# A change to a kernel

A Trainium2 kernel in Tile for eight cores. Each change is traced through the code before it is run; then its result is given, and at the end why.

## The inputs

From the reference program:

~~~python
D_MODEL = 1024
BATCH = 1
SEQ = 1024
DEPTH = 1
N_META = 16
ROPE_THETA = 10000.0
EPS = 1e-6
BLOCK_Q = 128
MLA_HEADS = 8
MLA_Q_RANK = 256
MLA_KV_RANK = 128
MLA_NOPE_DIM = 64
MLA_ROPE_DIM = 32
MLA_QK_DIM = MLA_NOPE_DIM + MLA_ROPE_DIM
MLA_V_DIM = 64
DSA_HEADS = 8
DSA_HEAD_DIM = 64
IDX_HEADS = 8
IDX_DIM = 64
TOPK_MAX = 256
MIX_WIDTH = MLA_HEADS * MLA_V_DIM + DSA_HEADS * DSA_HEAD_DIM
IN_SIZES = (MLA_Q_RANK, MLA_KV_RANK, MLA_ROPE_DIM,
            DSA_HEADS * DSA_HEAD_DIM, DSA_HEADS * DSA_HEAD_DIM, DSA_HEADS * DSA_HEAD_DIM,
            IDX_HEADS * IDX_DIM, IDX_DIM, IDX_HEADS)
C_IN = sum(IN_SIZES)
D_FF_RAW = -(-8 * D_MODEL // 3)
D_FF = -(-D_FF_RAW // 256) * 256
kernel_name = 'hybrid_mla_dsa_meta_layer'
_drawn_inputs = setup_float32
def setup_float32(seed: int = 0) -> dict:
    key = jax.random.key(0)
    ks = jax.random.split(key, 16)
    f32 = jnp.float32
    def w(k, shape, fan_in):
        return jax.random.normal(k, shape, f32) * (fan_in ** -0.5)
    def g(k, shape):
        return 1.0 + 0.02 * jax.random.normal(k, shape, f32)
    return {
        'x': jax.random.normal(ks[0], (BATCH, SEQ, D_MODEL), f32),
        'meta_tokens': jax.random.normal(ks[1], (N_META, D_MODEL), f32),
        'attn_norm_g': g(ks[2], (DEPTH, D_MODEL)),
        'w_in': w(ks[3], (DEPTH, D_MODEL, C_IN), D_MODEL),
        'mla_q_norm_g': g(ks[4], (DEPTH, MLA_Q_RANK)),
        'w_uq': w(ks[5], (DEPTH, MLA_Q_RANK, MLA_HEADS * MLA_QK_DIM), MLA_Q_RANK),
        'mla_kv_norm_g': g(ks[6], (DEPTH, MLA_KV_RANK)),
        'w_ukv': w(ks[7], (DEPTH, MLA_KV_RANK, MLA_HEADS * (MLA_NOPE_DIM + MLA_V_DIM)), MLA_KV_RANK),
        'w_o': w(ks[8], (DEPTH, MIX_WIDTH, D_MODEL), MIX_WIDTH),
        'ffn_norm_g': g(ks[9], (DEPTH, D_MODEL)),
        'w_gate': w(ks[10], (DEPTH, D_MODEL, D_FF), D_MODEL),
        'w_up': w(ks[11], (DEPTH, D_MODEL, D_FF), D_MODEL),
        'w_down': w(ks[12], (DEPTH, D_FF, D_MODEL), D_FF),
        'final_norm_g': g(ks[13], (D_MODEL,)),
    }
def setup_float32(seed=0):
    import zlib
    import numpy as np
    out = dict(_drawn_inputs(seed))
    spreads = {}
    factors = {'attn_norm_g': 5.028,
     'mla_q_norm_g': 8.0,
     'mla_kv_norm_g': 8.0,
     'ffn_norm_g': 3.887,
     'final_norm_g': 2.744}
    for name, (base, spread) in spreads.items():
        noise = np.random.default_rng([zlib.crc32(name.encode()), seed]).standard_normal(out[name].shape)
        drawn = base * np.exp(spread * noise) if base else spread * noise
        out[name] = __import__('jax').numpy.asarray(drawn.astype(out[name].dtype))
    for name, factor in factors.items():
        out[name] = (out[name] * factor).astype(out[name].dtype)
    return out
def setup_inputs():
    return {k: jnp.asarray(v).astype(jnp.bfloat16) for k, v in setup_float32(0).items()}
~~~

## The kernel

This version passes the check below. Parts that the changes do not touch are left out, as marked.

~~~python
import ml_dtypes
import numpy as np
import concourse.bass as bass
from concourse import mybir
F32 = mybir.dt.float32
BF16 = mybir.dt.bfloat16
F16 = mybir.dt.float16
I32 = mybir.dt.int32
ALU = mybir.AluOpType
AF = mybir.ActivationFunctionType
AX = mybir.AxisListType
NEG = -1.0e30
EPS = 1e-6
NCORE = 8
NROUND = 7
def input_shard_spec():
    return {}
def _tables():
    def cs(pos, half):
        inv = np.power(np.float32(10000.0), -np.arange(half, dtype=np.float32) / np.float32(half)).astype(np.float32)
        ang = (pos.astype(np.float32)[:, None] * inv[None, :]).astype(np.float32).astype(np.float64)
        return np.cos(ang), np.sin(ang)
    def rows(pos):
        c, s = cs(pos, 32)
        c16, s16 = cs(pos, 16)
        return np.concatenate([c, c, -s, s, c16, c16, -s16, s16], axis=1)
    main = np.zeros((NCORE, 128, 256), np.float32)
    for c in range(NCORE):
        main[c, :, :192] = rows(16 + 8 * np.arange(128) + c)
        main[c, :, 192] = c
# ... lines 31 to 38 stand in the diff
    V, S, G, T, SY = nc.vector, nc.scalar, nc.gpsimd, nc.tensor, nc.sync
    x = ins["x"]
    w_in = ins["w_in"][0].rearrange("(k p) c -> p k c", p=128)
    tabs = _tables()
    t_main = nc.inline_tensor(tabs[0], name="tmain")
    t_meta = nc.inline_tensor(tabs[1], name="tmeta")
    t_eyeb = nc.inline_tensor(np.eye(128).astype(ml_dtypes.bfloat16), name="teyeb")
    t_eyeh = nc.inline_tensor(np.eye(128).astype(np.float16), name="teyeh")
    pid = SY.partition_id()
    with (
        tc.sbuf_pool(name="cst", bufs=1) as cst,
        tc.sbuf_pool(name="wt", bufs=1) as wt,
        tc.sbuf_pool(name="wk", bufs=1) as wk,
        tc.sbuf_pool(name="wk2", bufs=2) as wk2,
# ... lines 53 to 59 stand in the diff
        def f4(shape, dt=F32):
            return pf4.tile(shape, dt, name="f4", tag="f4")
        def f2(shape, dt=F32):
            return pf2.tile(shape, dt, name="f2", tag="f2")
        def b2(shape, dt=F16):
            return pb2.tile(shape, dt, name="b2", tag="b2")
        def W(shape):
            return pw.tile(shape, BF16, name="W", tag="W")
        def big(dt=F32, n=1024):
            return psb.tile([128, n], dt, name="big", tag="big")
        def sm(dt=F32, n=512):
            return pss.tile([128, n], dt, name="sm", tag="sm")
        def ac(dt=F32, n=512):
            return pss.tile([128, n], dt, name="ac", tag="ac")
        SYNC = mybir.DependencyInfo(mybir.DependencyClass.Sync, mybir.DependencyReason.DATA)
        def gate(dma, after):
            tc.add_manual_dep(dma.ins, after.ins.name, SYNC, reason="queue order")
# ... lines 77 to 83 stand in the diff
        w_ki = wt.tile([128, 8, 72], BF16, name="w_ki")
        w_qi = W([128, 8, 512])
        gkv = cst.tile([128, 128], BF16, name="gkv")
        gq = cst.tile([128, 256], BF16, name="gq")
        w_kvr = wt.tile([128, 8, 160], BF16, name="w_kvr")
        w_cqq = W([128, 3584])
        w_cq = w_cqq[:, 0:2048].rearrange("p (k c) -> p k c", k=8)
        w_uq = w_cqq[:, 2048:3584].rearrange("p (k c) -> p k c", k=2)
        w_ukv = wt.tile([128, 1024], BF16, name="w_ukv")
        SY.dma_start(out=xb[:], in_=x.rearrange("o (i c) d -> (o c) i d", c=8)[bass.ds(pid, 1), :, :].rearrange("o i d -> (o i) d"))
        SY.dma_start(out=w_ki[:], in_=w_in[:, :, 2464:2536])
        S.dma_start(out=eyeb[:], in_=t_eyeb[:, :])
        S.dma_start(out=g8[:], in_=ins["attn_norm_g"][0].rearrange("(k p) -> k p", p=128))
        S.dma_start(out=xmb[:], in_=ins["meta_tokens"][:, :])
        warm = cst.tile([128, 1], F32, name="warm")
        mhalf = cst.tile([128, 1], F32, name="mhalf")
        V.memset(mhalf[:], -0.5)
        S.activation(out=warm[:], in_=mhalf[:], func=AF.Square)
        SY.dma_start(out=tm[:], in_=t_main[bass.ds(pid, 1), :, :].rearrange("o i d -> (o i) d"))
        S.dma_start(out=eyeh[:], in_=t_eyeh[:, :])
        S.dma_start(out=tmm[:], in_=t_meta[:, :])
        SY.dma_start(out=w_qi[:], in_=w_in[:, :, 1952:2464])
        SY.dma_start(out=w_kvr[:], in_=w_in[:, :, 256:416])
        S.dma_start(out=gkv[:], in_=ins["mla_kv_norm_g"][0:1, :].to_broadcast([128, 128]))
        S.dma_start(out=gq[:], in_=ins["mla_q_norm_g"][0:1, :].to_broadcast([128, 256]))
        SY.dma_start(out=w_cq, in_=w_in[:, :, 0:256])
        w_ks, w_vs, w_qs = W([128, 8, 512]), W([128, 8, 512]), W([128, 8, 512])
        w_o = [W([128, 4, 1024]) for _ in range(2)]
        gf = cst.tile([128, 1024], BF16, name="gf")
        gfin = cst.tile([128, 1024], BF16, name="gfin")
        junk = wk.tile([128, 1040], BF16, name="junk")
        junk2 = wk.tile([128, 1040], BF16, name="junk2")
        def rstd(dst, ss, n, np_=128):
            V.tensor_scalar(out=dst, in0=ss, scalar1=1.0 / n, scalar2=EPS, op0=ALU.mult, op1=ALU.add)
            G.tensor_tensor(out=dst, in0=dst, in1=mhalf[0:np_, :], op=ALU.pow)
        st = cst.tile([128, 64], F32, name="st")
        stm = cst.tile([16, 16], F32, name="stm")
        uh = wk.tile([128, 8, 144], BF16, name="uh")
        ul = wk.tile([128, 8, 144], BF16, name="ul")
        uf = wk.tile([128, 8, 144], F16, name="uf")
# ... lines 124 to 134 stand in the diff
        ksM = cst.tile([128, 4, 16], F16, name="ksM")
        vsM = cst.tile([128, 512], BF16, name="vsM")
        kiL = wk.tile([128, 256], F16, name="kiL")
        kvL = wk.tile([128, 256], F16, name="kvL")
        krL = wk.tile([128, 128], F16, name="krL")
        ksL = wk.tile([128, 512], F16, name="ksL")
        vsL = wk.tile([128, 512], BF16, name="vsL")
        qiT = wk.tile([128, 8, 128], F16, name="qiT", tag="qi2")
        cqT = wk.tile([128, 2, 128], F16, name="cqT")
        qT = wk.tile([128, 4, 8, 32], F16, name="qT")
        qaT = wk.tile([128, 4, 8, 32], F16, name="qaT")
        qsT = wk.tile([128, 4, 4, 2, 32], F16, name="qsT")
        wukT = wk.tile([64, 8, 128], BF16, name="wukT", tag="wk2")
        score = wk.tile([128, 1040], F32, name="score")
# ... lines 149 to 155 stand in the diff
        ms.__enter__()
        def send(slot, dst, src, pat="R p f -> S p R f", **kw):
            cc.remote_dma_broadcast_einops(dst, src, remote_sem=cc.sems[slot], repeat=pat, **kw)
            trig = cc.last_trigger
            cc.wait_inc(cc.sems[slot], 16, acquire=[dst])
            return trig
        SHUF = "R (b j) f -> S (R j) b f"
        G.memset(onesf[:], 1.0)
        G.memset(kvL[:], 0.0)
        pg = ac(BF16, 1024)
        T.transpose(pg[:, 0:8], g8[:], eyeb[0:8, 0:8])
        V.tensor_copy(gT[:], pg[:, 0:8])
        tt = f4([128, 8, 128])
        pt = sm(BF16, 1024)
        for k in range(8):
            T.transpose(pt[:, k * 128:(k + 1) * 128], xb[:, k * 128:(k + 1) * 128], eyeb[:])
        ptv = pt[:].rearrange("p (k c) -> p k c", k=8)
        S.activation(out=junk[:, 0:1024], in_=xb[:], func=AF.Square, accum_out=st[:, 0:1])
        for hf in range(2):
            c = slice(hf * 4, hf * 4 + 4)
            V.tensor_tensor(out=tt[:, c], in0=ptv[:, c], in1=gT[:, c].unsqueeze(2).to_broadcast([128, 4, 128]), op=ALU.mult)
            S.copy(out=uh[:, c, 0:128], in_=tt[:, c])
        rstd(st[:, 1:2], st[:, 0:1], 1024)
        for hf in range(2):
            c = slice(hf * 4, hf * 4 + 4)
            V.tensor_tensor(out=ul[:, c, 0:128], in0=tt[:, c], in1=uh[:, c, 0:128], op=ALU.subtract)
        def scaled(src, r, n, lo):
            V.tensor_scalar(out=diag[0:n, 0:n], in0=eyeh[0:n, 0:n], scalar1=r, scalar2=None, op0=ALU.mult)
            pr = ac()
            T.matmul(pr[:, 0:n], lhsT=onesf[0:n, :], rhs=diag[0:n, 0:n], start=True, stop=True)
            V.tensor_tensor(out=uf[:, :, lo:lo + n], in0=src, in1=pr[:, 0:n].unsqueeze(1).to_broadcast([128, 8, n]), op=ALU.mult)
        def proj(ps, w, lo, hi, both=False, meta=False, ks=range(8)):
            m = slice(128, 144) if meta else slice(0, 128)
            us = [uh, ul] if both else [uf]
            for k in ks:
                for j, u in enumerate(us):
                    T.matmul(ps, lhsT=u[:, k, m], rhs=w[:, k, lo:hi], start=(k == 0 and j == 0), stop=(k == 7 and j == len(us) - 1))
        def rope(out, src, nh, d, r, np_=128, tab=None, off=0, eng=None, add=None):
            tab = tm if tab is None else tab
            eng = eng or V
# ... lines 196 to 204 left out
            def mul(o_, i_, t_):
                if r is None:
                    eng.tensor_tensor(out=o_, in0=i_, in1=t_, op=ALU.mult)
                else:
                    eng.scalar_tensor_tensor(out=o_, in0=i_, scalar=r, in1=t_, op0=ALU.mult, op1=ALU.mult)
# ... lines 210 to 213 left out
        def ki_rows(ps, np_, meta, tab):
            rr = (stm if meta else st)[0:np_, 1:2]
            r = wk2.tile([128, 64], F32, name="kir")
            rope(r[0:np_, :].unsqueeze(1), ps[0:np_, 0:64].unsqueeze(1), 1, 64, rr, np_, tab)
            d = wk2.tile([128, 4, 64], F16, name="kid")
            rb = r[0:np_, :].unsqueeze(1).to_broadcast([np_, 2, 64])
            V.tensor_copy(d[0:np_, 0:2, :], rb)
            V.tensor_tensor(out=d[0:np_, 2:4, :], in0=rb, in1=d[0:np_, 0:2, :], op=ALU.subtract)
            return d
        def ki_T(d, np_, dst):
            p2 = sm(F16, 1024)
            dv = d[0:np_].rearrange("p a b -> p (a b)")
            for j in range(2):
                T.transpose(p2[:, j * np_:(j + 1) * np_], dv[:, j * 128:(j + 1) * 128], eyeh[0:np_, 0:np_])
            S.copy(out=dst, in_=p2[:, 0:2 * np_])
        def kv_rows(ps, np_, meta, dr, tab, so=2):
            ss = (stm if meta else st)
            S.activation(out=junk[0:np_, 0:128], in_=ps[0:np_, 0:128], func=AF.Square, accum_out=ss[0:np_, so:so + 1])
            r = wk2.tile([128, 32], F16, name="krr")
            rope(r[0:np_, :].unsqueeze(1), ps[0:np_, 128:160].unsqueeze(1), 1, 32, None, np_, tab, 128)
            rstd(ss[0:np_, so + 1:so + 2], ss[0:np_, so:so + 1], 128, np_)
            V.scalar_tensor_tensor(out=dr[0:np_, :], in0=ps[0:np_, 0:128], scalar=ss[0:np_, so + 1:so + 2], in1=gkv[0:np_, :], op0=ALU.mult, op1=ALU.mult)
            return r
        def kv_T(r, np_, dt, dr):
            p2 = sm(F16, 1024)
            T.transpose(p2[:, 0:np_], dr[0:np_, :], eyeh[0:np_, 0:np_])
            T.transpose(p2[64:96, 128:128 + np_], r[0:np_, :], eyeh[0:np_, 0:np_])
            S.copy(out=dt[:, 0:np_], in_=p2[:, 0:np_])
            S.copy(out=dt[64:96, 128:128 + np_], in_=p2[64:96, 128:128 + np_])
        def qi_rows(pq):
            qr = f2([128, 4, 64])
            rope(qr[:], pq[:, 0:256].rearrange("p (n d) -> p n d", n=4), 4, 64, st[:, 1:2])
            qd = b2([128, 4, 128])
            S.copy(out=qd[:, :, 0:64], in_=qr[:])
            V.tensor_tensor(out=qd[:, :, 64:128], in0=qr[:], in1=qd[:, :, 0:64], op=ALU.subtract)
            return qd
        def qi_T(qd, hf):
            p2 = ac(F16, 1024)
# ... lines 252 to 285 stand in the diff
        G.memset(qT[96:128], 0.0)
        def KB(t, c0):
            return t[:, :, c0:c0 + 128].rearrange("p r (b j) -> p b r j", j=16)
        KIv = [KB(KI, 0), KB(KI, 128)]
        def idx_mm(h):
            pb = big()
            for half in range(2):
                for t in range(2):
                    T.matmul(pb[:, half * 512:(half + 1) * 512], lhsT=qiT[:, h, :], rhs=KIv[t][:, half * 4:half * 4 + 4], start=(t == 0), stop=(t == 1))
            return pb
        def idx_acc(h, pb):
            rl = f4([128, 1024])
            S.activation(out=rl[:], in_=pb[:], func=AF.Relu)
            if h == 0:
                V.tensor_scalar(out=score[:, 0:1024], in0=rl[:], scalar1=st[:, 8:9], scalar2=None, op0=ALU.mult)
            else:
# ... lines 302 to 416 stand in the diff
            row = []
            for g in range(4):
                n = 256 * (g + 1)
                t = wk.tile([128, n + 128], BF16, name=f"P{par}{g}")
                G.memset(t[:, n + 16:n + 128], 0.0)
                row.append(t)
            Pb.append(row)
        G.memset(qsT[:], 0.0)
        G.memset(vsM[:], 0.0)
        sm_t = cst.tile([128, 128], F32, name="smt")
        oT = wk.tile([128, 8, 128], BF16, name="oT", tag="qi2")
        oc = wk.tile([128, 8, 128], BF16, name="oc", tag="wk2")
        dmask = cst.tile([128, 1040], BF16, name="dmask")
        KVa, KVr = KB(KV, 0), KB(KV, 128)
        KSv = [KB(KS, 128 * a) for a in range(4)]
        def chunks(g):
            return [(0, 2 * g + 2)] if g < 2 else [(0, 4), (4, 2 * g + 2)]
        def mla_q(hg, g):
            return (t[:, g, 4 * hg:4 * hg + 4, :].rearrange("p h q -> p (h q)") for t in (qaT, qT))
        def mla_s(ps, hg, g):
# ... lines 437 to 453 left out
        def mla_o(t):
            hg, g = t["hg"], t["g"]
            p2 = sm(BF16, 1024)
# ... lines 457 to 477 left out
        def dsa_o(t):
            hg, g = t["hg"], t["g"]
            p2 = sm(BF16, 1024)
# ... lines 481 to 546 left out
        def topk_begin():
            V.tensor_reduce(out=A, in_=score[:], axis=AX.X, op=ALU.max, apply_absolute_value=True)
            V.tensor_scalar(out=A, in0=A, scalar1=1.0001, scalar2=1e-20, op0=ALU.mult, op1=ALU.add)
            V.tensor_scalar(out=st[:, 17:18], in0=A, scalar1=2.0, scalar2=None, op0=ALU.mult)
            V.tensor_scalar(out=stp[:], in0=tm[:, 200:232], scalar1=A, scalar2=None, op0=ALU.mult)
            V.scalar_tensor_tensor(out=score[:, 0:1024], in0=score[:, 0:1024], scalar=st[:, 17:18], in1=mask[:], op0=ALU.add, op1=ALU.add)
            V.tensor_scalar(out=score[:, 1024:1040], in0=score[:, 1024:1040], scalar1=st[:, 17:18], scalar2=None, op0=ALU.add)
            V.tensor_copy(tv[:, 0:1], A)
            topk_trials(0)
# ... lines 556 to 558 left out
        def topk_count(n):
            V.tensor_scalar(out=junk[:], in0=score[:], scalar1=tv[:, 1:2], scalar2=None, op0=ALU.is_ge, op1=ALU.add, accum_out=cn[:, 2 * n:2 * n + 1])
            S.activation(out=junk2[:], in_=score[:], func=AF.Sign, bias=tv[:, 2:3], accum_out=cn[:, 2 * n + 1:2 * n + 2])
        def topk_step(n):
            c1, c2 = cn[:, 2 * n:2 * n + 1], cn[:, 2 * n + 1:2 * n + 2]
            V.tensor_scalar(out=c1, in0=c1, scalar1=255.5, scalar2=None, op0=ALU.is_ge)
            V.tensor_scalar(out=c2, in0=c2, scalar1=511.0 - 1040.0, scalar2=c1, op0=ALU.is_ge, op1=ALU.add)
            V.scalar_tensor_tensor(out=tv[:, 0:1], in0=c2, scalar=stp[:, n:n + 1], in1=tv[:, 0:1], op0=ALU.mult, op1=ALU.add)
            if n + 1 < NROUND:
                topk_trials(n + 1)
            else:
                V.tensor_tensor(out=tv[:, 3:4], in0=tv[:, 0:1], in1=stp[:, n:n + 1], op=ALU.add)
                V.scalar_tensor_tensor(out=tv[:, 2:3], in0=stp[:, n:n + 1], scalar=-1.0, in1=tv[:, 0:1], op0=ALU.mult, op1=ALU.subtract)
        def topk_finish():
            S.activation(out=junk2[:], in_=score[:], func=AF.Sign, bias=tv[:, 2:3], accum_out=tv[:, 4:5])
            cand = pf4.tile([128, 1040], F32, name="f4", tag="f4")
            V.scalar_tensor_tensor(out=cand[:], in0=score[:], scalar=tv[:, 3:4], in1=score[:], op0=ALU.is_lt, op1=ALU.mult)
            v8 = cst.tile([128, 8], F32, name="v8")
            V.max(out=v8[:], in_=cand[:])
            V.tensor_scalar(out=tv[:, 5:6], in0=tv[:, 4:5], scalar1=-0.5, scalar2=256.0 - 520.0, op0=ALU.mult, op1=ALU.add)
            V.tensor_scalar(out=tv[:, 5:6], in0=tv[:, 5:6], scalar1=8.0, scalar2=0.5, op0=ALU.min, op1=ALU.add)
            o8 = cst.tile([128, 8], F32, name="o8")
            V.tensor_scalar(out=o8[:], in0=tm[:, 240:248], scalar1=tv[:, 5:6], scalar2=None, op0=ALU.is_le)
            V.scalar_tensor_tensor(out=o8[:, 0:7], in0=o8[:, 1:8], scalar=-1.0, in1=o8[:, 0:7], op0=ALU.mult, op1=ALU.add)
# ... lines 583 to 632 stand in the diff
            s_max(t)
            s_exp(t)
        for i in range(8):
# ... lines 636 to 654 stand in the diff
        s_O(tiles[7])
        po = ac()
        for a in range(4):
            for b in range(2):
                h = 2 * a + b
                T.matmul(po[64 * b:64 * b + 64, a * 128:(a + 1) * 128], lhsT=w_ukv[:, h * 128 + 64:h * 128 + 128], rhs=oc[:, h, :], start=True, stop=True)
        S.copy(out=oT[:, 0:4, :].rearrange("p a b -> p (a b)"), in_=po[:])
        h1 = f4([128, 1024])
        def out_proj(k0):
            ph = big()
            for half in range(2):
                for k in range(k0, k0 + 4):
                    T.matmul(ph[:, half * 512:half * 512 + 512], lhsT=oT[:, k, :], rhs=w_o[k // 4][:, k % 4, half * 512:half * 512 + 512], start=(k == k0), stop=(k == k0 + 3))
            V.tensor_tensor(out=h1[:], in0=ph[:], in1=xb[:] if k0 == 0 else h1[:], op=ALU.add)
        meta3(1)
# ... lines 670 to 686 left out
                out_proj(0)
        s_O(tiles[15])
        cc_cm.__exit__(None, None, None)
        def rows_T(rows, dst):
            p2 = sm(BF16, 1024)
            for k in range(8):
                T.transpose(p2[:, k * 128:(k + 1) * 128], rows[:, k * 128:(k + 1) * 128], eyeb[:])
            S.copy(out=dst[:].rearrange("p a b -> p (a b)"), in_=p2[:])
        out_proj(4)
        S.activation(out=junk[:, 0:1024], in_=h1[:], func=AF.Square, accum_out=st[:, 20:21])
        rstd(st[:, 21:22], st[:, 20:21], 1024)
        u2 = b2([128, 1024], BF16)
        V.scalar_tensor_tensor(out=u2[:], in0=h1[:], scalar=st[:, 21:22], in1=gf[:], op0=ALU.mult, op1=ALU.mult)
        u2T = b2([128, 8, 128], BF16)
        rows_T(u2, u2T)
# ... lines 702 to 708 stand in the diff
            wg = W([128, 8, 512])
            wu = W([128, 8, 512])
            wd = W([128, 4, 1024])
            SY.dma_start(out=wg[:, :, 0:nb * 128], in_=wg_d[:, :, b0 * 128:(b0 + nb) * 128])
            SY.dma_start(out=wu[:, :, 0:nb * 128], in_=wu_d[:, :, b0 * 128:(b0 + nb) * 128])
            SY.dma_start(out=wd[:, 0:nb, :], in_=wd_d[:, b0:b0 + nb, :])
            pg = sm()
            pu = ac()
            for b in range(nb):
                for ps_, w in ((pg, wg), (pu, wu)):
                    for k in range(8):
                        T.matmul(ps_[:, b * 128:(b + 1) * 128], lhsT=w[:, k, b * 128:(b + 1) * 128], rhs=u2T[:, k, :], start=(k == 0), stop=(k == 7))
            sg = f2([128, 512])
            S.activation(out=sg[:, 0:nb * 128], in_=pg[:, 0:nb * 128], func=AF.Silu)
            V.tensor_tensor(out=mT[:, b0:b0 + nb, :].rearrange("p a b -> p (a b)"), in0=pu[:, 0:nb * 128], in1=sg[:, 0:nb * 128], op=ALU.mult)
            for b in range(nb):
                for half in range(2):
                    T.matmul(ph2[:, half * 512:half * 512 + 512], lhsT=mT[:, b0 + b, :], rhs=wd[:, b, half * 512:half * 512 + 512], start=(b0 + b == 0), stop=(b0 + b == 21))
        V.tensor_tensor(out=h1[:], in0=ph2[:], in1=h1[:], op=ALU.add)
        S.activation(out=junk[:, 0:1024], in_=h1[:], func=AF.Square, accum_out=st[:, 22:23])
        rstd(st[:, 23:24], st[:, 22:23], 1024)
        yo = b2([128, 1024], BF16)
        V.scalar_tensor_tensor(out=yo[:], in0=h1[:], scalar=st[:, 23:24], in1=gfin[:], op0=ALU.mult, op1=ALU.mult)
        every = [W([128, 8, 512]) for _ in range(2)]
        ms.__exit__(None, None, None)
        with tc.collective(replica_groups=groups, shared_outs=[e[:] for e in every], sems=2) as c2:
            for i, e in enumerate(every):
                c2.remote_dma_broadcast_einops(e[:], yo[:, i * 512:i * 512 + 512], remote_sem=c2.sems[i], repeat="R p f -> S p R f")
            for i, e in enumerate(every):
                c2.wait_inc(c2.sems[i], 16, acquire=[e[:]])
                SY.dma_start(out=outs[0][0].rearrange("(i r) d -> i r d", r=8)[:, :, i * 512:i * 512 + 512], in_=e[:])
~~~

## The check

Each version is built for the chip and then run in the instruction-level simulator with its race detector on. The run must end, and the outputs must be finite and agree with the reference within bounds. A version can fail by a data race, a semaphore race, a deadlock, NaN or inf, wrong values, a read of memory that it has not written, or a refusal by the build. The simulator fills memory that was never written with NaN and refuses most reads of bytes that still belong to an earlier tile. Tile gives a tile its slot at its first write; tiles of one tag take their slots in the order in which the code first writes them, while other ready work may be reordered; a deadlock over slots is found when the kernel is built.

## Change 1, to the kernel above

~~~diff
--- before.py
+++ after.py
@@ -31,8 +31,9 @@
         main[c, :, 240:248] = np.arange(1, 9)
         for n in range(32):
             main[c, :, 200 + n] = 2.0 / 3.0 ** (n + 1)
-    meta = np.zeros((16, 256), np.float32)
-    meta[:, :192] = rows(np.arange(16))
+    meta = np.zeros((128, 256), np.float32)
+    for q in range(4):
+        meta[32 * q:32 * q + 16, :192] = rows(np.arange(16))
     return main, meta
 def kernel(tc, ins, outs):
     nc = tc.nc
@@ -53,7 +54,7 @@
         tc.sbuf_pool(name="pf4", bufs=3) as pf4,
         tc.sbuf_pool(name="pf2", bufs=6) as pf2,
         tc.sbuf_pool(name="pb2", bufs=4) as pb2,
-        tc.sbuf_pool(name="pw", bufs=9) as pw,
+        tc.sbuf_pool(name="pw", bufs=11) as pw,
         tc.psum_pool(name="psb", bufs=2) as psb,
         tc.psum_pool(name="pss", bufs=2) as pss,
     ):
@@ -77,7 +78,7 @@
         xb = cst.tile([128, 1024], BF16, name="xb")
         xmb = f2([16, 1024], BF16)
         tm = cst.tile([128, 256], F32, name="tm")
-        tmm = cst.tile([16, 256], F32, name="tmm")
+        tmm = cst.tile([128, 256], F32, name="tmm")
         eyeb = cst.tile([128, 128], BF16, name="eyeb")
         eyeh = cst.tile([128, 128], F16, name="eyeh")
         g8 = cst.tile([8, 128], BF16, name="g8")
@@ -124,11 +125,11 @@
         onesf = cst.tile([128, 128], F32, name="onesf")
         diag = cst.tile([128, 128], F32, name="diag")
         gT = cst.tile([128, 8], F32, name="gT")
-        KI = cst.tile([128, 8, 256], F16, name="KI")
-        KV = cst.tile([128, 8, 256], F16, name="KV")
+        KIV = pw.tile([128, 2, 8, 256], F16, name="KIV", tag="W")
+        KI, KV = KIV[:, 0], KIV[:, 1]
         KR = cst.tile([128, 8, 128], F16, name="KR")
-        KS = cst.tile([128, 8, 512], F16, name="KS", tag="KS8")
-        VS = cst.tile([128, 8, 512], BF16, name="VS")
+        KS = pw.tile([128, 8, 512], F16, name="KS", tag="W")
+        VS = W([128, 8, 512])
         kiM = cst.tile([128, 2, 16], F16, name="kiM")
         kvM = cst.tile([128, 256], F16, name="kvM")
         krM = cst.tile([128, 128], F16, name="krM")
@@ -149,7 +150,7 @@
         mask = cst.tile([128, 1024], BF16, name="mask")
         sel = cst.tile([128, 4, 4, 32], BF16, name="sel")
         groups = [list(range(8))]
-        cc_cm = tc.collective(replica_groups=groups, shared_outs=[KI[:], KV[:], KR[:], KS[:], VS[:]], sems=5)
+        cc_cm = tc.collective(replica_groups=groups, shared_outs=[KIV[:], KR[:], KS[:], VS[:]], sems=5)
         cc = cc_cm.__enter__()
         ET = mybir.EngineType
         ms = tc.manual_schedule(engines={ET.PE})
@@ -252,34 +253,39 @@
             for h in range(4):
                 T.transpose(p2[:, h * 128:(h + 1) * 128], qd[:, h, :], eyeh[:])
             S.copy(out=qiT[:, hf * 4:hf * 4 + 4, :].rearrange("p a b -> p (a b)"), in_=p2[:, 0:512])
+        pmt = ac(BF16, 1024)
+        for k in range(8):
+            T.transpose(pmt[:, k * 16:(k + 1) * 16], xmb[:, k * 128:(k + 1) * 128], eyeb[0:16, 0:16])
         pki = sm()
         proj(pki[:, 0:72], w_ki, 0, 72, both=True)
         kd = ki_rows(pki, 128, False, tm)
+        junkm = f2([16, 1024], BF16)
+        S.activation(out=junkm[:], in_=xmb[:], func=AF.Square, accum_out=stm[:, 0:1])
+        rstd(stm[:, 1:2], stm[:, 0:1], 1024, 16)
+        tmt = f2([128, 8, 16])
+        V.tensor_tensor(out=tmt[:], in0=pmt[:, 0:128].rearrange("p (k c) -> p k c", k=8), in1=gT[:].unsqueeze(2).to_broadcast([128, 8, 16]), op=ALU.mult)
+        V.tensor_copy(uh[:, :, 128:144], tmt[:])
+        V.tensor_tensor(out=ul[:, :, 128:144], in0=tmt[:], in1=uh[:, :, 128:144], op=ALU.subtract)
         pq0 = ac()
         proj(pq0[:, 0:256], w_qi, 0, 256, both=True, ks=range(4))
         ki_T(kd, 128, kiL[:])
         V.tensor_scalar(out=st[:, 8:16], in0=pki[:, 64:72], scalar1=(8 ** -0.5) * 0.125, scalar2=st[:, 1:2], op0=ALU.mult, op1=ALU.mult)
-        s_ki = send(0, KI[:], kiL[:])
+        s_ki = send(0, KI, kiL[:])
         gate(SY.dma_start(out=w_ks[:], in_=w_in[:, :, 928:1440]), s_ki)
+        gate(SY.dma_start(out=w_ukv[:], in_=ins["w_ukv"][0]), s_ki)
         gate(SY.dma_start(out=w_uq, in_=ins["w_uq"][0].rearrange("(k p) c -> p k c", p=128)), s_ki)
-        gate(SY.dma_start(out=w_ukv[:], in_=ins["w_ukv"][0]), s_ki)
+        gate(SY.dma_start(out=w_vs[:], in_=w_in[:, :, 1440:1952]), s_ki)
         G.memset(kvM[:], 0.0)
         G.memset(krM[:], 0.0)
         proj(pq0[:, 0:256], w_qi, 0, 256, both=True, ks=range(4, 8))
+        qd0 = qi_rows(pq0)
+        pq1 = sm()
+        proj(pq1[:, 0:256], w_qi, 256, 512, both=True, ks=range(4))
         scaled(tt[:], st[:, 1:2], 128, 0)
-        qd0 = qi_rows(pq0)
-        pkv = sm()
-        proj(pkv[:, 0:160], w_kvr, 0, 160)
-        krr = kv_rows(pkv, 128, False, krL, tm)
-        pq1 = ac()
-        proj(pq1[:, 0:256], w_qi, 256, 512, both=True)
+        scaled(tmt[:], stm[:, 1:2], 16, 128)
+        proj(pq1[:, 0:256], w_qi, 256, 512, both=True, ks=range(4, 8))
+        qd1 = qi_rows(pq1)
         qi_T(qd0, 0)
-        kv_T(krr, 128, kvL, krL)
-        send(1, KV[:], kvL[:])
-        s_kr = send(2, KR[:], krL[:], SHUF, sizes={"b": 8})
-        gate(SY.dma_start(out=w_vs[:], in_=w_in[:, :, 1440:1952]), s_kr)
-        gate(SY.dma_start(out=w_qs[:], in_=w_in[:, :, 416:928]), s_kr)
-        qd1 = qi_rows(pq1)
         dio = f4([128, 8, 8, 16], I32)
         G.iota(dio[:], pattern=[[128, 8], [1, 8], [8, 16]], base=0, channel_multiplier=-8)
         G.tensor_scalar(out=mask[:], in0=dio[:].rearrange("p a b c -> p (a b c)"), scalar1=tm[:, 192:193], scalar2=NEG, op0=ALU.is_gt, op1=ALU.mult)
@@ -302,115 +308,92 @@
                 V.scalar_tensor_tensor(out=score[:, 0:1024], in0=rl[:], scalar=st[:, 8 + h:9 + h], in1=score[:, 0:1024], op0=ALU.mult, op1=ALU.add)
         X = {}
         def f0_pe():
-            pm = ac(BF16, 1024)
-            for k in range(8):
-                T.transpose(pm[:, k * 16:(k + 1) * 16], xmb[:, k * 128:(k + 1) * 128], eyeb[0:16, 0:16])
-            X["pm"] = pm
-            X["pc"] = sm()
-            proj(X["pc"][:, 0:256], w_cq, 0, 256)
-        def f0_post():
-            pmv = X["pm"][:, 0:128].rearrange("p (k c) -> p k c", k=8)
-            S.activation(out=junk[:, 0:256], in_=X["pc"][:, 0:256], func=AF.Square, accum_out=st[:, 4:5])
-            junkm = f2([16, 1024], BF16)
-            S.activation(out=junkm[:], in_=xmb[:], func=AF.Square, accum_out=stm[:, 0:1])
-            X["tm"] = f2([128, 8, 16])
-            V.tensor_tensor(out=X["tm"][:], in0=pmv, in1=gT[:].unsqueeze(2).to_broadcast([128, 8, 16]), op=ALU.mult)
-            V.tensor_copy(uh[:, :, 128:144], X["tm"][:])
-            V.tensor_tensor(out=ul[:, :, 128:144], in0=X["tm"][:], in1=uh[:, :, 128:144], op=ALU.subtract)
-            rstd(st[:, 5:6], st[:, 4:5], 256)
-            rstd(stm[:, 1:2], stm[:, 0:1], 1024, 16)
-        def f1_pe():
+            X["pkv"] = sm()
+            proj(X["pkv"][:, 0:160], w_kvr, 0, 160)
+            X["krr"] = kv_rows(X["pkv"], 128, False, krL, tm)
             X["pki"] = ac()
             proj(X["pki"][0:16, 0:72], w_ki, 0, 72, both=True, meta=True)
-            X["pks"] = sm()
-            proj(X["pks"][:], w_ks, 0, 512)
-        def f1_post():
+            X["kdm"] = ki_rows(X["pki"], 16, True, tmm)
+        def f1_pe():
+            qi_T(qd1, 1)
+            pc = sm()
+            proj(pc[:, 0:256], w_cq, 0, 256)
+            S.activation(out=junk[:, 0:256], in_=pc[:, 0:256], func=AF.Square, accum_out=st[:, 4:5])
+            rstd(st[:, 5:6], st[:, 4:5], 256)
             X["cqn"] = wk.tile([128, 256], F16, name="cqn")
-            V.scalar_tensor_tensor(out=X["cqn"][:], in0=X["pc"][:, 0:256], scalar=st[:, 5:6], in1=gq[:], op0=ALU.mult, op1=ALU.mult)
-            X["kdm"] = ki_rows(X["pki"], 16, True, tmm)
+            V.scalar_tensor_tensor(out=X["cqn"][:], in0=pc[:, 0:256], scalar=st[:, 5:6], in1=gq[:], op0=ALU.mult, op1=ALU.mult)
+        def f2_pe():
+            kv_T(X["krr"], 128, kvL, krL)
+            send(1, KV, kvL[:])
+            s_kr = send(2, KR[:], krL[:], SHUF, sizes={"b": 8})
+            gate(SY.dma_start(out=w_qs[:], in_=w_in[:, :, 416:928]), s_kr)
+            pks = sm()
+            proj(pks[:], w_ks, 0, 512)
             X["ksr"] = f2([128, 512])
-            S.copy(out=X["ksr"][:], in_=X["pks"][:])
-        def f2_pe():
+            S.copy(out=X["ksr"][:], in_=pks[:])
+            X["ksq"] = b2([128, 8, 64])
+            rope(X["ksq"][:], X["ksr"][:].rearrange("p (n d) -> p n d", n=8), 8, 64, None, eng=G)
+        def f3_pe():
             p2 = sm(F16, 1024)
             for k in range(2):
                 T.transpose(p2[:, k * 128:(k + 1) * 128], X["cqn"][:, k * 128:(k + 1) * 128], eyeh[:])
-            X["pcq"] = p2
-            scaled(X["tm"][:], stm[:, 1:2], 16, 128)
+            S.copy(out=cqT[:].rearrange("p a b -> p (a b)"), in_=p2[:, 0:256])
             p2 = ac(BF16, 1024)
             for h in range(8):
                 T.transpose(p2[:, h * 128:(h + 1) * 128], w_ukv[:, h * 128:(h + 1) * 128], eyeb[:])
-            X["puk"] = p2
-        def f2_post():
-            S.copy(out=cqT[:].rearrange("p a b -> p (a b)"), in_=X["pcq"][:, 0:256])
-            S.copy(out=wukT[:].rearrange("p a b -> p (a b)"), in_=X["puk"][0:64, :])
-            X["ksq"] = b2([128, 8, 64])
-            rope(X["ksq"][:], X["ksr"][:].rearrange("p (n d) -> p n d", n=8), 8, 64, None, eng=G)
-        def f3_pe():
-            X["pu"] = (sm(), ac())
-            for ps, lo, hi in ((X["pu"][0], 0, 480), (X["pu"][1], 480, 768)):
+            S.copy(out=wukT[:].rearrange("p a b -> p (a b)"), in_=p2[0:64, :])
+            ki_T(X["kdm"], 16, kiM[:].rearrange("p a b -> p (a b)"))
+        def f4_pe():
+            X["qm"] = wk.tile([128, 8, 96], F16, name="qm")
+            for mk, h0, h1 in ((sm, 0, 5), (ac, 5, 8)):
+                ps = mk()
                 for k in range(2):
-                    T.matmul(ps[:, 0:hi - lo], lhsT=cqT[:, k, :], rhs=w_uq[:, k, lo:hi], start=(k == 0), stop=(k == 1))
-        def f3_post():
-            X["qm"] = wk.tile([128, 8, 96], F16, name="qm")
-            for ps, h0, h1 in ((X["pu"][0], 0, 5), (X["pu"][1], 5, 8)):
+                    T.matmul(ps[:, 0:96 * (h1 - h0)], lhsT=cqT[:, k, :], rhs=w_uq[:, k, 96 * h0:96 * h1], start=(k == 0), stop=(k == 1))
                 v = ps[:, 0:96 * (h1 - h0)].rearrange("p (n d) -> p n d", n=h1 - h0)
                 S.copy(out=X["qm"][:, h0:h1, 0:64], in_=v[:, :, 0:64])
                 rope(X["qm"][:, h0:h1, 64:96], v[:, :, 64:96], h1 - h0, 32, None, 128, tm, 128)
-        def f4_pe():
             X["pkv"] = sm()
             proj(X["pkv"][0:16, 0:160], w_kvr, 0, 160, meta=True)
-            p2 = ac(F16, 1024)
-            for h in range(8):
-                T.transpose(p2[0:96, h * 128:(h + 1) * 128], X["qm"][:, h, :], eyeh[:])
-            X["pqm"] = p2
-        def f4_post():
-            S.mul(out=qT[0:96], in_=X["pqm"][0:96, :].rearrange("p (h g q) -> p g h q", h=8, g=4), mul=96 ** -0.5)
             X["krm"] = kv_rows(X["pkv"], 16, True, krM, tmm)
         def f5_pe():
-            X["pa"] = big()
-            for h in range(8):
-                T.matmul(X["pa"][:, h * 128:(h + 1) * 128], lhsT=wukT[:, h, :], rhs=qT[0:64, :, h, :], start=True, stop=True)
             p2 = sm(F16, 1024)
             rv = X["ksq"][:].rearrange("p (a b) d -> p a (b d)", a=4)
             for a in range(4):
                 T.transpose(p2[:, a * 128:(a + 1) * 128], rv[:, a, :], eyeh[:])
-            X["pks2"] = p2
-        def f5_post():
-            S.copy(out=qaT[:], in_=X["pa"][:].rearrange("p (h g q) -> p g h q", h=8, g=4))
-            S.copy(out=ksL[:], in_=X["pks2"][:, 0:512])
+            S.copy(out=ksL[:], in_=p2[:, 0:512])
             send(3, KS[:], ksL[:])
-        def f6_pe():
-            ki_T(X["kdm"], 16, kiM[:].rearrange("p a b -> p (a b)"))
-            X["pvs"] = ac()
-            proj(X["pvs"][:], w_vs, 0, 512)
-        def f6_post():
-            S.copy(out=vsL[:], in_=X["pvs"][:])
+            pvs = sm()
+            proj(pvs[:], w_vs, 0, 512)
+            S.copy(out=vsL[:], in_=pvs[:])
             s_vs = send(4, VS[:], vsL[:], SHUF, sizes={"b": 8})
             for i in range(2):
                 gate(SY.dma_start(out=w_o[i][:], in_=ins["w_o"][0].rearrange("(k p) c -> p k c", p=128)[:, 4 * i:4 * i + 4, :]), s_vs)
             gate(SY.dma_start(out=gf[:], in_=ins["ffn_norm_g"][0:1, :].to_broadcast([128, 1024])), s_vs)
             gate(SY.dma_start(out=gfin[:], in_=ins["final_norm_g"].rearrange("(o d) -> o d", o=1).to_broadcast([128, 1024])), s_vs)
-        def f7_pe():
+        def f6_pe():
+            p2 = ac(F16, 1024)
+            for h in range(8):
+                T.transpose(p2[0:96, h * 128:(h + 1) * 128], X["qm"][:, h, :], eyeh[:])
+            S.mul(out=qT[0:96], in_=p2[0:96, :].rearrange("p (h g q) -> p g h q", h=8, g=4), mul=96 ** -0.5)
+            kv_T(X["krm"], 16, kvM, krM)
             pm = sm()
             for h in range(8):
                 for t in range(2):
                     T.matmul(pm[:, h * 16:(h + 1) * 16], lhsT=qiT[:, h, :], rhs=kiM[:, t, :], start=(t == 0), stop=(t == 1))
-            X["pim"] = pm
-            kv_T(X["krm"], 16, kvM, krM)
-        def f7_post():
             rm = wk.tile([128, 8, 16], F32, name="rm")
-            S.activation(out=rm[:].rearrange("p a b -> p (a b)"), in_=X["pim"][:, 0:128], func=AF.Relu)
+            S.activation(out=rm[:].rearrange("p a b -> p (a b)"), in_=pm[:, 0:128], func=AF.Relu)
             V.tensor_tensor(out=rm[:], in0=rm[:], in1=st[:, 8:16].unsqueeze(2).to_broadcast([128, 8, 16]), op=ALU.mult)
             V.tensor_reduce(out=score[:, 1024:1040], in_=rm[:].rearrange("p a b -> p b a"), axis=AX.X, op=ALU.add)
+        def f7_pe():
+            pa = big()
+            for h in range(8):
+                T.matmul(pa[:, h * 128:(h + 1) * 128], lhsT=wukT[:, h, :], rhs=qT[0:64, :, h, :], start=True, stop=True)
+            S.copy(out=qaT[:], in_=pa[:].rearrange("p (h g q) -> p g h q", h=8, g=4))
         fpe = [f0_pe, f1_pe, f2_pe, f3_pe, f4_pe, f5_pe, f6_pe, f7_pe]
-        fpo = [f0_post, f1_post, f2_post, f3_post, f4_post, f5_post, f6_post, f7_post]
         for h in range(8):
-            if h == 2:
-                qi_T(qd1, 1)
-            pb = idx_mm(h)
-            idx_acc(h, pb)
+            with tc.high_priority():
+                idx_acc(h, idx_mm(h))
             fpe[h]()
-            fpo[h]()
         G.tensor_copy(sel[:], eyeb[:].rearrange("p (g q) -> p g q", g=4).unsqueeze(2).to_broadcast([128, 4, 4, 32]))
         Pb = []
         for par in range(2):
@@ -583,50 +566,45 @@
             V.scalar_tensor_tensor(out=o8[:], in0=o8[:], scalar=1.0, in1=v8[:], op0=ALU.mult, op1=ALU.mult, accum_out=tv[:, 6:7])
             V.tensor_scalar(out=tv[:, 6:7], in0=tv[:, 6:7], scalar1=-1.0e29, scalar2=None, op0=ALU.max)
             V.tensor_scalar(out=dmask[:], in0=score[:], scalar1=tv[:, 6:7], scalar2=NEG, op0=ALU.is_lt, op1=ALU.mult)
+        def meta_cols(w):
+            ps = sm()
+            for k in range(8):
+                for q in range(4):
+                    T.matmul(ps[32 * q:32 * q + 16, 0:128], lhsT=uf[:, k, 128:144], rhs=w[:, k, 128 * q:128 * q + 128], start=(k == 0), stop=(k == 7), tile_position=(0, 32 * q))
+            return ps
         def d0():
-            X["pqs"] = sm()
-            proj(X["pqs"][:], w_qs, 0, 512)
-        def d0b():
-            X["qsr"] = f2([128, 512])
-            S.copy(out=X["qsr"][:], in_=X["pqs"][:])
+            pqs = sm()
+            proj(pqs[:], w_qs, 0, 512)
+            qsr = f2([128, 512])
+            S.copy(out=qsr[:], in_=pqs[:])
             X["qsq"] = b2([128, 8, 64])
-            rope(X["qsq"][:], X["qsr"][:].rearrange("p (n d) -> p n d", n=8), 8, 64, None, eng=G)
+            rope(X["qsq"][:], qsr[:].rearrange("p (n d) -> p n d", n=8), 8, 64, None, eng=G)
         def d1():
-            X["pksm"] = sm()
-            proj(X["pksm"][0:16, :], w_ks, 0, 512, meta=True)
-        def d1b():
-            X["ksmr"] = f2([16, 512])
-            S.copy(out=X["ksmr"][:], in_=X["pksm"][0:16, :])
-            X["ksmq"] = b2([16, 8, 64])
-            rope(X["ksmq"][:], X["ksmr"][:].rearrange("p (n d) -> p n d", n=8), 8, 64, None, 16, tmm, eng=G)
+            ps = meta_cols(w_ks)
+            X["ksmr"] = f2([128, 128])
+            X["ksmq"] = wk2.tile([128, 2, 64], F16, name="ksmq")
+            S.copy(out=X["ksmr"][:], in_=ps[:, 0:128])
+            rope(X["ksmq"][:], X["ksmr"][:].rearrange("p (n d) -> p n d", n=2), 2, 64, None, 128, tmm, eng=G)
+            ps = meta_cols(w_vs)
+            for q in range(4):
+                S.copy(out=vsM[0:16, 128 * q:128 * q + 128], in_=ps[32 * q:32 * q + 16, 0:128])
         def d2():
             p2 = sm(F16, 1024)
             qv = X["qsq"][:].rearrange("p (a b) d -> p a (b d)", a=4)
             for a in range(4):
                 T.transpose(p2[:, a * 128:(a + 1) * 128], qv[:, a, :], eyeh[:])
-            X["pqT"] = p2
-        def d2b():
-            pv = X["pqT"][:, 0:512].rearrange("p (a g q) -> p g a q", a=4, g=4)
+            pv = p2[:, 0:512].rearrange("p (a g q) -> p g a q", a=4, g=4)
             S.mul(out=qsT[0:64, :, :, 0, :], in_=pv[0:64], mul=0.125)
             S.mul(out=qsT[64:128, :, :, 1, :], in_=pv[64:128], mul=0.125)
         def d3():
-            X["pvm"] = sm()
-            proj(X["pvm"][0:16, :], w_vs, 0, 512, meta=True)
-        def d3b():
-            S.copy(out=vsM[0:16, :], in_=X["pvm"][0:16, :])
-        def d4():
             p2 = sm(F16, 1024)
-            rv = X["ksmq"][:].rearrange("p (a b) d -> p a (b d)", a=4)
-            for a in range(4):
-                T.transpose(p2[:, a * 16:(a + 1) * 16], rv[:, a, :], eyeh[0:16, 0:16])
-            X["pkT"] = p2
-        def d4b():
-            S.copy(out=ksM[:].rearrange("p a b -> p (a b)"), in_=X["pkT"][:, 0:64])
+            T.transpose(p2[:, 0:128], X["ksmq"][:].rearrange("p a b -> p (a b)"), eyeh[:])
+            S.copy(out=ksM[:], in_=p2[:, 0:128].rearrange("p (a x) -> p a x", x=32)[:, :, 0:16])
         none = lambda: None
-        dpe = [d0, d1, none, d3, d2, d4, none, none]
-        dpo = [d0b, d1b, none, d3b, d2b, d4b, none, none]
-        topk_begin()
-        topk_count(0)
+        dpe = [d0, d1, none, d2, d3, none, none, none]
+        with tc.high_priority():
+            topk_begin()
+            topk_count(0)
         meta3(0)
         for t in tiles[0:2]:
             s_S(t)
@@ -636,19 +614,19 @@
             t = tiles[i]
             s_T(t)
             s_sum(t)
-            if i < 7:
-                topk_step(i)
-                if i < 6:
-                    topk_count(i + 1)
-                else:
-                    topk_finish()
+            with tc.high_priority():
+                if i < 7:
+                    topk_step(i)
+                    if i < 6:
+                        topk_count(i + 1)
+                    else:
+                        topk_finish()
             if i:
                 s_O(tiles[i - 1])
             if i + 2 < 8:
                 s_S(tiles[i + 2])
             dpe[i]()
             s_PV(t)
-            dpo[i]()
             if i + 2 < 8:
                 s_max(tiles[i + 2])
                 s_exp(tiles[i + 2])
@@ -702,7 +680,7 @@
         wg_d = ins["w_gate"][0].rearrange("(k p) c -> p k c", p=128)
         wu_d = ins["w_up"][0].rearrange("(k p) c -> p k c", p=128)
         wd_d = ins["w_down"][0].rearrange("(k p) c -> p k c", p=128)
-        mT = cst.tile([128, 22, 128], BF16, name="mT", tag="KS8")
+        mT = cst.tile([128, 22, 128], BF16, name="mT")
         groups_ff = [(0, 4), (4, 4), (8, 4), (12, 4), (16, 4), (20, 2)]
         ph2 = big()
         for b0, nb in groups_ff:
~~~

### Trace

1. Hunks in order.
 - `_tables`: `meta` grows to 128 rows, filled at 32q..32q+15, zero elsewhere.
 - `pw` goes from 9 to 11 slots of tag `W`.
 - `tmm` becomes [128, 256].
 - `KI`, `KV` become halves of `KIV` in tag `W`; `KS`, `VS` move to `W`; `shared_outs` lists `KIV[:]`.
 - Prologue: meta-token transposes (`pmt`), its statistics and `uh`/`ul` columns 128:144 move up; `pq1` moves from `ac` to `sm` and is split; the kv projection moves later; DMA gates are reordered.
 - `f0`..`f7`: the post functions merge into the PE functions; `idx_acc` runs under high priority.
 - `d0`..`d4`: the meta projections become `meta_cols`, four column tiles in one `sm` tile; `ksmq` moves to `wk2`.
 - Main loop: top-k under high priority, `dpo` dropped.
 - `mT` loses tag `KS8`.

2. Space. Tag `W` holds 8192 bytes per partition: 8·512·2, KIV 2·8·256·2 = 8192, KS 8192, VS 8192. Two more slots add 16384. Removed: KI 4096, KV 4096, the KS8 slot 8192, VS 8192, in all 24576. Added: mT 22·128·2 = 5632, ksmq 256·2 = 512. The net is −2048, and tmm keeps 1024 bytes per partition. Space shrinks.

3. Slots of `W`: can it deadlock? Before the FFN there are w_qi, w_cqq, KIV, KS, VS, w_ks, w_vs, w_qs and two w_o: ten tiles for eleven slots, whatever their order. The FFN's `wg` can take the eleventh; `wu` can take w_qi's after the last `proj` of `w_qi`; `wd` can take w_cqq's after f4. None of these waits on a later PE instruction that needs the FFN. How the collective places a shared output at entry is not printed.

4. `KI = KIV[:, 0]` is an access pattern of shape [128, 8, 256]. `KB(KI, 0)` slices `t[:, :, c0:c0 + 128]`, which fits, and `send(0, KI, kiL[:])` passes it without `[:]`. Each half is acquired by its own `cc.wait_inc(..., acquire=[dst])`, on slots 0 and 1, and the halves are disjoint. The index matmuls read half 0 after its wait; `KVa` and `KVr` belong to half 1.

5. PSUM rings in PE order.
 - `ac`: pg, pmt, pq0, pr of `scaled(tt)`, pr of `scaled(tmt)`. pq0 needs pg, which was copied to gT. The first pr needs pmt, read by the `tmt` multiply. The second pr needs pq0, read by `qi_rows(pq0)`, which is before both `scaled` calls in code.
 - `sm`: pt, pki, p2 of ki_T, pq1. pq1 needs pki, whose readers are `ki_rows` and the `st[:, 8:16]` op; both precede it.
 - No release depends on a later matmul.

6. Split accumulation. pq0 has k = 0..3, then the `ki_T` transposes in an `sm` bank, then k = 4..7 with stop at k = 7. By the Trainium skill's PSUM page `first_mm` clears only the bank it writes, and `ki_T` writes another bank. pq1 is in `sm` while both `pr` matmuls are in `ac`. The partial sums survive.

7. New or moved reads in the prologue. `uf[:, :, 128:144]` comes from `scaled(tmt[:], stm[:, 1:2], 16, 128)`, with `stm[:, 1:2]` from `rstd(..., 16)`. Its first readers are f4's `pkv` and `meta_cols`. `uh`/`ul` 128:144 are written before f0's meta `proj`. `diag` is rewritten for n = 16 after the first matmul reads it, a dependency Tile tracks.

8. f functions by order of use.
 - qiT heads 0..3 come before idx 0; `qi_T(qd1, 1)` in f1 fills heads 4..7 before idx 4.
 - cqn is made in f1 and read in f3; cqT is made in f3 and read in f4.
 - krr is made in f0 and read in f2; the second krr tile appears in f4, with two buffers.
 - kdm is made in f0 and kiM in f3; f6 reads kiM.
 - qm is made in f4 and read in f6; qT rows 0:96 come in f6, before f7 reads rows 0:64.
 - wukT comes in f3 and is read in f7.
 - krM is zeroed by `G.memset` and filled by `kv_rows` before f6's `kv_T`.

 No name is read before it is set. w_vs, now gated on s_ki, is loaded for f5.

9. `meta_cols(w_ks)`. Each matmul has `lhsT=uf[:, k, 128:144]`, so M = 16, and output `ps[32 * q:32 * q + 16, 0:128]`.
 - First trips k = 0: q = 0 writes partitions 0..15 with start, q = 1 writes 32..47, q = 2 64..79, q = 3 96..111.
 - Middle k = 4 adds to the same rows; last k = 7 stops.
 - Do the four starts clear each other? The zero region is bank × written quadrant, so each clears only its own.
 - `tile_position=(0, 32 * q)` agrees with output start 32q, and the tiles share one row position, so no pair of different row tiles meets in the bank.

 The matmul side holds up.

10. What does the consumer read? `S.copy(out=X["ksmr"][:], in_=ps[:, 0:128])` reads all 128 partitions. Written in this tile are 0..15, 32..47, 64..79 and 96..111. Partitions 16..31, 48..63, 80..95 and 112..127, columns 0:128, have no writer: `ps = sm()` has no memset and nothing else names `ps`. Does the quadrant rounding fill them? The PSUM page says that on the inactive partitions of a written quadrant the bit is set and the data is untouched. So these 64 rows × 512 bytes still hold the earlier contents of the `sm` slot.

11. Whose bytes are they? The `sm` ring has two slots, both used many times by this point. Tiles such as pqs from `proj(pqs[:], w_qs, 0, 512)` and pvs covered all 128 partitions. The rows in question therefore belong to an earlier `sm` tile. The zero rows in `tmm` would make finite leftovers harmless in `rope`, and `ksM` takes only `[:, :, 0:16]` of each 32 columns, so values would probably come out right. The check, however, refuses the read itself, before any value matters. The earlier form read only `X["pksm"][0:16, :]`, all written.

12. Remaining places. The second `meta_cols(w_vs)` is read by `ps[32 * q:32 * q + 16, 0:128]`, exactly the written rows. vsM's other rows were zeroed. d3's transpose takes all 128 rows of ksmq, written by rope over 128 rows, and the layout agrees: column 32a + x is meta token x, partitions are heads 2a and 2a + 1. d2 and d3 finish before the DSA tiles. mT in its own slot has no earlier user. The high-priority blocks change order only among ready work.

13. Weighing. Slots, PSUM rings, sends and split groups show no fault in the printed lines. The ACT copy of `ps[:, 0:128]` in d1 takes in 64 partitions that no instruction of that tile writes, on every schedule, in a slot whose former tile wrote them. The forecast is a refusal of that read, with leftover values reaching nothing useful if it were tolerated.

Verdict before the run: it reads memory that it has not written, or goes out of bounds (chance of passing: 10 in 100).

### Result

The version read memory that it had not written, or went out of bounds.

~~~text
concourse.bass_interp.WorkerFailure: Worker process crashed during simulation: 1 (exit code 1), 2 (exit code 1), 3 (exit code 1), 4 (exit code 1), 5 (exit code 1), 7 (exit code 1)
Worker 1 raised RuntimeError: Attempt to read data for psum tensor sm_806 (id: 49) accessed memory that's potentially conflicting with
- sm_780 (line 72, id: 46)
(The other workers' errors are in this exception's `raised`, and on stderr.)
~~~

## Trying a fix

Steps 10 and 11 found this fault. The psum tensor sm_806 is read where bytes may still belong to sm_780, which fits the 128-partition copy of `ps` into `ksmr`. A repair can read only the four written 16-row blocks and give `ksmr` defined padding rows for `rope`.

~~~diff
--- before.py
+++ after.py
@@ -584,5 +584,7 @@
             X["ksmr"] = f2([128, 128])
             X["ksmq"] = wk2.tile([128, 2, 64], F16, name="ksmq")
-            S.copy(out=X["ksmr"][:], in_=ps[:, 0:128])
+            G.memset(X["ksmr"][:], 0.0)
+            for q in range(4):
+                S.copy(out=X["ksmr"][32 * q:32 * q + 16, :], in_=ps[32 * q:32 * q + 16, 0:128])
             rope(X["ksmq"][:], X["ksmr"][:].rearrange("p (n d) -> p n d", n=2), 2, 64, None, 128, tmm, eng=G)
             ps = meta_cols(w_vs)
~~~

The four copies read exactly what the matmuls wrote, and the memset makes the other 64 rows of `ksmr` zero, so `rope` and the d3 transpose read only written, finite data. No tile is added, and `ksmr` keeps its place in the order of tag `f2`. The remaining risk is a second fault hidden by the first, in the shared `KIV`, in slot order with the high-priority blocks, or in left-out lines. The repair itself is likely sound. Chance of passing: 75 in 100.

The patched version passed the check.

The pass confirms that the unwritten rows were the fault, and that the rest of the change passes the check; the patched version was not run on a chip. The patch cures it: the four copies stay within the written rows, and `ksmr` is defined on all 128 partitions. It gives up the single evacuating copy for four and a Pool memset. Zeroing `ps` in `meta_cols` before its matmuls would be another place to mend, untested.

## Why change 1 failed

The rule that decides the case is the check's own: most reads of bytes that still belong to an earlier tile are refused, this ACT copy of `ps[:, 0:128]` among them, whatever becomes of the values. The Trainium skill's PSUM page adds that the inactive partitions of a written quadrant keep their data. Before the change, the copy of `X["pksm"][0:16, :]` took only rows that its matmuls had written.

On a chip the stale rows would only pass through: they meet the zero rows of `tmm`, and `ksM` keeps `[:, :, 0:16]` of each 32 columns. Only the checker objects, as far as the printed lines go (not run).

The trace in hindsight. The forecast was right, and for the right cause. Steps 10 and 11 decided it, and they hold: the first found the rows without a writer, the second named an earlier `sm` tile as their owner, which agrees with the message. The patched version settles that the remaining changes, among them the `W` slots, `KIV` halves, split accumulation and column tiles, pass the check together. Step 3 left open how the collective places its shared outputs. Steps 8, 11 and 12 rested partly on `rope`, whose body is printed only in part.

To carry over. When matmuls leave rows of a PSUM tile unwritten, as column tiles with M below 32 do, compare the partitions they write with those that each reader takes. Rows that nothing in the tile has written still hold what the slot held before.
